# A change to a kernel

A Trainium2 kernel in Tile for eight cores. Each change is traced through the code before it is run; then its result is given, and at the end why.

## The inputs

From the reference program:

~~~python
D_MODEL = 1024
BATCH = 1
SEQ = 256
DEPTH = 1
DEC_BATCH = 1
DEC_SEQ = 256
PAST_LEN = 128
A_HEADS = 8
A_KV_HEADS = 2
A_GROUP = A_HEADS // A_KV_HEADS
A_HEAD_DIM = 64
A_WIDTH = A_HEADS * A_HEAD_DIM
A_KV_WIDTH = A_KV_HEADS * A_HEAD_DIM
WINDOW = 128
BLOCK = 128
ROPE_DIM = A_HEAD_DIM // 4
ROPE_THETA = 500000.0
M_HEADS = 4
M_HEAD_DIM = 128
M_WIDTH = M_HEADS * M_HEAD_DIM
M_CHUNK = 128
CONV_W = 3
OFF_AQ = 0
OFF_AK = OFF_AQ + A_WIDTH
OFF_AV = OFF_AK + A_KV_WIDTH
OFF_MQ = OFF_AV + A_KV_WIDTH
OFF_MK = OFF_MQ + M_WIDTH
OFF_MV = OFF_MK + M_WIDTH
OFF_MO = OFF_MV + M_WIDTH
OFF_MG = OFF_MO + M_WIDTH
OFF_BG = OFF_MG + 4 * M_HEADS
IN_TOTAL = OFF_BG + 2 * D_MODEL
N_GROUPS = 4
EXPERTS_PER_GROUP = 4
N_EXPERTS = N_GROUPS * EXPERTS_PER_GROUP
TOP_K = 2
D_EXPERT = 512
EPS = 1e-6
NEG_BIG = -1e30
F32 = jnp.float32
kernel_name = "hybrid_bidir_swa_mlstm_hmoe_encoder"
~~~

The reference program's inputs, by name, type and shape, before any split over the cores:

~~~text
x_prompt: bfloat16 [1, 256, 1024]
x_sample: bfloat16 [1, 256, 1024]
c_prompt: bfloat16 [1, 1024]
c_sample: bfloat16 [1, 1024]
ada_w: bfloat16 [1, 1024, 6144]
ada_b: bfloat16 [1, 6144]
norm1_g: bfloat16 [1, 1024]
w_in: bfloat16 [1, 1024, 4880]
conv_w: bfloat16 [1, 3, 1024]
m_gate_b: bfloat16 [1, 16]
attn_sink: bfloat16 [1, 8]
head_norm_g: bfloat16 [1, 512]
w_up_attn: bfloat16 [1, 512, 1024]
w_up_mlstm: bfloat16 [1, 512, 1024]
w_out: bfloat16 [1, 1024, 1024]
norm2_g: bfloat16 [1, 1024]
rg_w: bfloat16 [1, 1024, 4]
rg_b: bfloat16 [1, 4]
re_w: bfloat16 [1, 1024, 16]
re_b: bfloat16 [1, 16]
w_gate: bfloat16 [1, 16, 1024, 512]
w_up: bfloat16 [1, 16, 1024, 512]
w_down: bfloat16 [1, 16, 512, 1024]
final_norm_g: bfloat16 [1024]
~~~

## The kernel

This version passes the check below. Parts that the changes do not touch are left out, as marked.

~~~python
import contextlib
import numpy as np
import ml_dtypes
from concourse import mybir
import concourse.bass as bass
from concourse.libnrt import PhysicalAddress, get_dma_mask_from_physical, logical_to_physical_core_id
FP = mybir.dt.float32
BF = mybir.dt.bfloat16
ACT = mybir.ActivationFunctionType
OP = mybir.AluOpType
AX = mybir.AxisListType
GROUP = [list(range(8))]
EPS = 1e-6
CAP = 96
NPASS = -(-512 // CAP)
ET = mybir.EngineType
J4 = ("core_b", "hbm")
ALL = ("core_a", "core_b", "hbm")
def input_shard_spec():
    return {
        "attn_sink": (None, J4),
        "head_norm_g": (None, J4),
        "ada_w": (None, ALL, None),
        "c_prompt": (None, ALL),
        "c_sample": (None, ALL),
        "w_gate": (None, ALL, None, None),
        "w_up": (None, ALL, None, None),
        "w_down": (None, ALL, None, None),
    }
def _core_table():
    t = np.zeros((8, 128, 40), np.float32)
    for r in range(8):
        t[r, :, 0] = 1.0 if r // 4 == 0 else 0.0
        t[r, :, 1] = 1.0 if r // 4 == 1 else 0.0
        t[r, :, 2 + r % 4] = 1.0
        for e in range(2):
            t[r, :, 6 + 16 * e + 2 * r + e] = 1.0
    return t
def _const_f32():
# ... lines 40 to 45 left out
    for q in range(128):
        if d[q] < 8:
            cos[q] = np.cos(ang[d[q]])
            sin[q] = -np.sin(ang[d[q]])
        elif d[q] < 16:
            cos[q] = np.cos(ang[d[q] - 8])
            sin[q] = np.sin(ang[d[q] - 8])
    return np.concatenate([cos, sin], axis=1)
def _const_bf16():
    p = np.arange(128)[:, None]
    f = np.arange(128)[None, :]
    eye = (p == f).astype(np.float32)
    swap = np.zeros((128, 128), np.float32)
    for q in range(128):
        if q % 64 < 8:
            swap[q + 8, q] = 1.0
        elif q % 64 < 16:
            swap[q - 8, q] = 1.0
    mu = np.where(f > p, -1e30, 0.0)
    ml = np.where(f < p, -1e30, 0.0)
    same = (p // 64) == (f // 64)
    strict = ((p < f) & same).astype(np.float32)
    blk = same.astype(np.float32)
    iota = np.broadcast_to(f + 1, (128, 128)).astype(np.float32)
    return np.concatenate([eye, swap, mu, ml, strict, iota, blk], axis=1).astype(ml_dtypes.bfloat16)
def kernel(tc, ins, outs):
    nc = tc.nc
    V, S, G, T = nc.vector, nc.scalar, nc.gpsimd, nc.tensor
    tab_d = nc.inline_tensor(_core_table(), name="tab_core")
    cf_d = nc.inline_tensor(_const_f32(), name="tab_f32")
    cb_d = nc.inline_tensor(_const_bf16(), name="tab_bf16")
    dq = nc.sync
    w_in = ins["w_in"]
    with tc.sbuf_pool(name="sb", bufs=1) as sb, tc.psum_pool(name="ps", bufs=6) as pp:
        cnt = [0]
        def tile(shape, dt=FP, name=None):
            cnt[0] += 1
            return cur[0].tile(shape, dt, name=name or f"t{cnt[0]}", tag=f"g{cnt[0]}")
        cur = [sb]
        stack = []
        def phase(name):
            if stack:
                stack.pop().__exit__(None, None, None)
            if name is None:
                cur[0] = sb
                return
            cm = tc.sbuf_pool(name=name, bufs=1, reuse_waits="tile")
            cur[0] = cm.__enter__()
            stack.append(cm)
        def keep(shape, dt=FP, name=None, tag=None):
            cnt[0] += 1
            return sb.tile(shape, dt, name=name or f"t{cnt[0]}", tag=tag or f"g{cnt[0]}")
        def ps(shape=(128, 512), dt=FP):
            cnt[0] += 1
            return pp.tile(list(shape), dt, name=f"p{cnt[0]}", tag="ps")
        def ps2(shape=(128, 512), dt=FP):
            cnt[0] += 1
            return pp.tile(list(shape), dt, name=f"p{cnt[0]}", tag="ps2", bufs=2)
        def mm(out, lhsT, rhs, start, stop, **k):
            return T.matmul(out, lhsT, rhs, start=start, stop=stop, **k)
        def wsl(off, n):
            return w_in[0, :, off:off + n] if isinstance(off, int) else w_in[0, :, bass.ds(off, n)]
        def kp(ap):
            return ap.rearrange("(k p) c -> p k c", p=128)
        def bch(v):
            return v.unsqueeze(2).broadcast_to([128, 4, 64])
        pbm = tc.sbuf_pool(name="pb", bufs=1, reuse_waits="tile")
        pb = pbm.__enter__()
        def kbt(shape, dt=FP, name=None):
            cnt[0] += 1
            return pb.tile(shape, dt, name=name or f"t{cnt[0]}", tag=f"g{cnt[0]}")
        phase("p0")
        rows = kbt([56, 128], BF, "rows")
        rows2 = kbt([22, 128], BF, "rows2")
        tab = keep([128, 40], FP, "tab")
        cf = keep([128, 512], FP, "cf")
        cb = keep([128, 896], BF, "cb")
        xs = tile([128, 2, 1024], BF, "xs")
        c2 = tile([128, 2], BF, "c2")
        wada1 = tile([128, 2048], BF, "wada1")
        wada2 = keep([128, 4096], BF, "wada2", tag="w8c")
        WA = keep([128, 8, 512], BF, "WA", tag="w8b")
        WT = kbt([128, 8, 336], BF, "WT")
# ... lines 129 to 132 left out
        RW = keep([128, 8, 20], BF, "RW")
# ... lines 134 to 140 left out
        S.dma_start(out=c2[:, 1:2], in_=ins["c_sample"][0, :].rearrange("(p o) -> p o", o=1))
        S.preload_act_table_set("exp_and_others")
        dq.dma_start(out=c2[:, 0:1], in_=ins["c_prompt"][0, :].rearrange("(p o) -> p o", o=1))
        dq.dma_start(out=wada1[:], in_=ins["ada_w"][0, :, 0:2048])
        dq.dma_start(out=cb[:, 0:256], in_=cb_d[:, 0:256])
        pid = nc.partition_id()
        jj = pid % 4
        ss = pid // 4
        with tc.If(pid < 4) as arm:
            for t in range(2):
                dq.dma_start(out=xs[:, t], in_=ins["x_prompt"][0, 128 * t:128 * t + 128, :])
        with arm.Else():
            for t in range(2):
                dq.dma_start(out=xs[:, t], in_=ins["x_sample"][0, 128 * t:128 * t + 128, :])
        dq.dma_start(out=WA[:, 0:4, 256:384], in_=kp(w_in[0, 0:512, bass.ds(jj * 128 + 768, 128)]))
        dq.dma_start(out=rows[0:48, :], in_=ins["ada_b"][0, :].rearrange("(a b) -> a b", b=128))
        dq.dma_start(out=rows[48:56, :], in_=ins["norm1_g"][0, :].rearrange("(a b) -> a b", b=128))
        dq.dma_start(out=tab[:], in_=tab_d[bass.ds(pid, 1), :, :].rearrange("o p c -> (o p) c"))
        eyeb, swapb, MU, ML, strict, iota, blkb = [cb[:, 128 * i:128 * (i + 1)] for i in range(7)]
        ropec, ropes = cf[:, 0:256], cf[:, 256:512]
        s0, s1 = tab[:, 0:1], tab[:, 1:2]
        parts = [kbt([128, 2, 16], FP, "part0"), kbt([128, 2, 32], FP, "part1")]
        allps = [kbt([128, 8, 32], FP, "allp0"), kbt([128, 8, 64], FP, "allp1")]
        reds = [kbt([128, 16], FP, "red0"), kbt([128, 32], FP, "red1")]
        AGM = tc.collective(replica_groups=GROUP, shared_outs=[allps[0][:], allps[1][:]], sems=2)
# ... lines 166 to 168 left out
        one = keep([128, 1], FP, "one")
# ... lines 170 to 173 left out
        V.memset(mhalf[:], -0.5)
        othr = keep([128, NPASS - 1], FP, "othr")
        for i in range(1, NPASS):
            V.memset(othr[:, i - 1:i], float(CAP * i))
        ovj = keep([128, NPASS - 1], FP, "ovj")
        onesb = keep([128, 128], BF, "onesb")
        onesf = keep([128, 128], FP, "onesf")
        def warm(n, w=512):
            if n == 0:
                return
            p = ps([128, 512])
            for _ in range(n):
                mm(p[:, 0:w], wm[:, 0:128], wm[:, 0:w], True, True)
        GP = kbt([128, 2, 128], FP, "GP")
        G.memset(GP[:], 0.0)
# ... lines 189 to 197 left out
        G.memset(mgf[:], 0.0)
        mv = kbt([128, 2, 129], FP, "mv")
        G.memset(mv[:, :, 128:129], 1.0)
        eyef = keep([128, 128], FP, "eyef")
        G.tensor_copy(eyef[:], eyeb)
        G.memset(onesb[:], 1.0)
        G.memset(onesf[:], 1.0)
        swapf = kbt([128, 128], FP, "swapf")
        G.tensor_copy(swapf[:], swapb)
        warm(7)
        cc = tile([128, 2], FP)
        cex = tile([128, 2], FP)
        sil = tile([128, 2], FP)
        silb = keep([128, 4], BF)
        S.activation(cex[:], c2[:], ACT.Tanh, scale=0.5)
        S.preload_act_table_set("natural_log_exp_and_others")
        V.tensor_scalar(out=cc[:], in0=c2[:], scalar1=0.5, scalar2=None, op0=OP.mult)
        V.scalar_tensor_tensor(out=sil[:], in0=cex[:], scalar=1.0, in1=cc[:], op0=OP.add, op1=OP.mult)
        V.tensor_copy(silb[:, 0:2], sil[:])
        V.tensor_tensor(out=silb[:, 2:4], in0=sil[:], in1=silb[:, 0:2], op=OP.subtract)
        msel = keep([128, 6, 8], FP, "msel")
        cols = keep([128, 78], FP, "cols")
        def mod_send(W, idx):
            n = 16 if idx == 0 else 32
            pm = ps([128, n, 4])
            for m in range(n):
                mm(pm[:, m, :], W[:, 128 * m:128 * m + 128], silb[:], True, True)
            V.tensor_reduce(out=parts[idx][:], in_=pm[:].rearrange("p m (c s) -> p s m c", c=2), axis=AX.X, op=OP.add)
            inc = agm.remote_dma_broadcast_einops(allps[idx][:], parts[idx][:].rearrange("p a b -> p (a b)"), remote_sem=agm.sems[idx], repeat="R p f -> S p R f")
            agm.wait_inc(agm.sems[idx], inc, acquire=[allps[idx][:]])
        def mod_recv(idx):
            i0, i1 = ((0, 2), (2, 6))[idx]
            n = 8 * (i1 - i0)
            mo = msel[:, i0:i1, :].rearrange("p i k -> p (i k)")
            V.tensor_reduce(out=reds[idx][:], in_=allps[idx][:].rearrange("p r (s m) -> p m s r", s=2)[:, :, bass.ds(ss, 1), :].rearrange("p m s r -> p (m s) r"), axis=AX.X, op=OP.add)
            V.tensor_tensor(out=mo, in0=reds[idx][:], in1=cols[:, 8 * i0:8 * i1], op=OP.add)
        mod_send(wada1, 0)
        warm(4)
        V.tensor_copy(WA[0:1, 0, 384:385], parts[0][0:1, 0, 0:1])
        dq.dma_start(out=WA[:, 4:8, 256:384], in_=kp(w_in[0, 512:1024, bass.ds(jj * 128 + 768, 128)]))
        dq.dma_start(out=WA[:, :, 384:512], in_=kp(wsl(jj * 128 + 1280, 128)))
        dq.dma_start(out=WT[:, :, 64:192], in_=kp(wsl(jj * 128 + 1792, 128)))
        dq.dma_start(out=WT[:, :, 192:320], in_=kp(wsl(jj * 128 + 2304, 128)))
        dq.dma_start(out=WT[:, :, 0:64], in_=kp(wsl((jj // 2) * 64 + 640, 64)))
        dq.dma_start(out=WT[:, :, 320:336], in_=kp(wsl(2816, 16)))
        dq.dma_start(out=wada2[:, 0:2048], in_=ins["ada_w"][0, :, 2048:4096])
        dq.dma_start(out=wada2[:, 2048:4096], in_=ins["ada_w"][0, :, 4096:6144])
        dq.dma_start(out=rows2[16:19, :], in_=ins["conv_w"][0, :, bass.ds(jj * 128, 128)])
        dq.dma_start(out=rows2[19:22, :], in_=ins["conv_w"][0, :, bass.ds(jj * 128 + 512, 128)])
        dq.dma_start(out=rows2[0:8, :], in_=ins["norm2_g"][0, :].rearrange("(a b) -> a b", b=128))
        dq.dma_start(out=rows2[8:16, :], in_=ins["final_norm_g"][:].rearrange("(a b) -> a b", b=128))
        dq.dma_start(out=WA[:, :, 0:128], in_=kp(wsl(jj * 128, 128)))
        dq.dma_start(out=WA[:, :, 128:192], in_=kp(wsl((jj // 2) * 64 + 512, 64)))
        for g4 in range(4):
            dq.dma_start(out=mgb[32 * g4:32 * g4 + 1, :], in_=ins["m_gate_b"][0:1, bass.ds(jj + (0, 8, 4, 12)[g4], 1)])
        dq.dma_start(out=cf[:], in_=cf_d[:, :])
        dq.dma_start(out=cb[:, 256:896], in_=cb_d[:, 256:896])
        dq.dma_start(out=hngb[:], in_=ins["head_norm_g"][0:1, :].broadcast_to([128, 128]))
        dq.dma_start(out=sinkb[:], in_=ins["attn_sink"][0:1, :].broadcast_to([128, 2]))
        ssq = tile([128, 3], FP, "ssq")
        msq = tile([128, 2], FP, "msq")
        junk = tile([128, 2, 1024], BF, "junk")
        S.activation(junk[:, 0], xs[:, 0, :], ACT.Square, scale=1.0 / 32, accum_out=ssq[:, 0:1])
        S.activation(junk[:, 1, 640:], xs[:, 1, 640:], ACT.Square, scale=1.0 / 32, accum_out=ssq[:, 1:2])
        V.scalar_tensor_tensor(out=junk[:, 1, 0:640], in0=xs[:, 1, 0:640], scalar=1.0 / 1024, in1=xs[:, 1, 0:640], op0=OP.mult, op1=OP.mult, accum_out=ssq[:, 2:3])
        V.tensor_scalar(out=msq[:, 0:1], in0=ssq[:, 0:1], scalar1=EPS, scalar2=None, op0=OP.add)
        V.scalar_tensor_tensor(out=msq[:, 1:2], in0=ssq[:, 1:2], scalar=EPS, in1=ssq[:, 2:3], op0=OP.add, op1=OP.add)
        rs = tile([128, 2], FP, "rs")
        S.activation(rs[:], msq[:], ACT.Ln)
        S.activation(rs[:], rs[:], ACT.Exp, scale=-0.5)
        pr2 = ps([128, 96], BF)
        T.transpose(pr2[:, 0:56], rows[:], eyeb[0:56, 0:56])
        dh = tile([128, 2, 128], BF, "dh")
        dl = tile([128, 2, 128], BF, "dl")
        V.tensor_copy(cols[:, 0:56], pr2[:, 0:56])
        S.activation(dh[:, 1, :], eyeb, ACT.Copy, scale=rs[:, 1:2])
        S.preload_act_table_set("exp_and_others")
        V.tensor_scalar(out=dh[:, 0, :], in0=eyeb, scalar1=rs[:, 0:1], scalar2=None, op0=OP.mult)
# ... lines 276 to 291 left out
        V.scalar_tensor_tensor(out=a1[:], in0=msel[:, 1, :], scalar=1.0, in1=cols[:, 48:56], op0=OP.add, op1=OP.mult)
        sh1 = msel[:, 0, :]
        h32s = {}
        def gsrc(p):
            return p[:, bass.ds(jj + 320, 13)][:, 0:13:4].rearrange("p (d f) -> p d f", d=2)
        def h_aff(eng, out, k):
            src = pts[k // 2][:, k % 2, :]
            if eng is S:
                S.activation(out, src, ACT.Identity, scale=a1[:, k:k + 1], bias=sh1[:, k:k + 1])
            else:
                V.tensor_scalar(out=out, in0=src, scalar1=a1[:, k:k + 1], scalar2=sh1[:, k:k + 1], op0=OP.mult, op1=OP.add)
# ... lines 303 to 305 left out
        def eng_of(k):
            return S if k % 4 < 2 else V
        def h_lo(eng, k):
            eng.tensor_tensor(out=hL[:, k, :], in0=h32s[k][:], in1=hT[:, k, :], op=OP.subtract)
# ... lines 310 to 333 left out
        def pm_lo(k0, k1):
            for k in ks[k0:k1]:
                for p, W in ((pmq, WA[:, :, 256:384]), (pmk, WA[:, :, 384:512])):
                    mm(p[:], W[:, k, :], hL[:, k, :], False, k == 7)
# ... lines 338 to 348 left out
        dq.dma_start(out=rb[:, 0:4], in_=ins["rg_b"][0:1, :].broadcast_to([128, 4]))
        dq.dma_start(out=rb[:, 4:20], in_=ins["re_b"][0:1, :].broadcast_to([128, 16]))
        dq.dma_start(out=RW[:, :, 0:4], in_=kp(ins["rg_w"][0]))
        dq.dma_start(out=RW[:, :, 4:20], in_=kp(ins["re_w"][0]))
# ... lines 353 to 380 left out
        def proj_qk(i, k0, k1):
            for k in range(k0, k1):
                mm(pqk[i][:], WA[:, k, 128 * i:128 * i + 128], hT[:, k, :], k == 0, False)
                mm(pqk[i][:], WA[:, k, 128 * i:128 * i + 128], hL[:, k, :], False, k == 7)
            if k1 == 8:
                S.activation(qk32[:, i], pqk[i][:], ACT.Copy, scale=0.125 if i == 0 else 1.0)
                G.tensor_tensor(out=ro[:, i], in0=qk32[:, i], in1=ropec, op=OP.mult)
# ... lines 388 to 392 left out
        V.scalar_tensor_tensor(out=cacc[:], in0=csg[:], scalar=1.0, in1=cacc[:], op0=OP.add, op1=OP.mult)
        V.tensor_scalar(out=gf[0:1, :], in0=pg[64:65, :], scalar1=mgf[64:65], scalar2=None, op0=OP.add)
        ab = kbt([64, 256], FP)
        V.scalar_tensor_tensor(out=ab[:], in0=gf[:], scalar=-1.0, in1=gf[:], op0=OP.mult, op1=OP.max)
# ... lines 397 to 401 left out
        def swap_qk(i):
            prp[i] = ps([128, 256])
            mm(prp[i][:], swapf[:], qk32[:, i, :], True, True)
        def rope(i):
            V.tensor_tensor(out=rw[:, i], in0=prp[i][:], in1=ropes, op=OP.mult)
            V.tensor_tensor(out=ro[:, i], in0=ro[:, i], in1=rw[:, i], op=OP.add)
# ... lines 408 to 412 left out
        MM = kbt([64, 256], FP)
        V.scalar_tensor_tensor(out=lf[:], in0=gf[:], scalar=0.0, in1=ab[:], op0=OP.min, op1=OP.subtract)
        V.tensor_tensor_scan(out=Bc[:], data0=onesr[:], data1=lf[:], initial=0.0, op0=OP.mult, op1=OP.add)
        V.tensor_tensor(out=uu[:], in0=gi[:], in1=Bc[:], op=OP.subtract)
        G.tensor_copy(nu[0:1, 0], uu[0:1, :])
        G.tensor_copy(nu[32:33, 0], uu[32:33, ::-1])
        V.tensor_tensor_scan(out=MM[:], data0=onesr[:], data1=uu[:], initial=0.0, op0=OP.mult, op1=OP.max)
# ... lines 420 to 427 left out
        G.tensor_tensor(out=nu[0:1, 1], in0=MM[0:1, :], in1=Bc[0:1, :], op=OP.add)
        G.tensor_tensor(out=nu[32:33, 1], in0=MM[32:33, ::-1], in1=Bc[32:33, ::-1], op=OP.add)
# ... lines 430 to 437 left out
        G.tensor_scalar(out=og[:], in0=og[:], scalar1=1.0, scalar2=None, op0=OP.add)
# ... lines 439 to 443 left out
        def bg(m0, m1):
            for m in range(m0, m1):
                cl = 128 * (m % 8)
                for k in range(8):
                    for c in range(2):
                        mm(pbg[m // 8][:, m % 8, :], Wbg[m // 8][:, k, cl:cl + 128], ho[:, c, k, :], k == 0 and c == 0, k == 7 and c == 1)
        def bg_tanh(i):
            S.activation(bgt[:, 8 * i:8 * i + 8, :], pbg[i][:], ACT.Tanh, scale=0.5)
# ... lines 452 to 458 left out
        def o_gate(t):
            V.reciprocal(og[:, t], og[:, t])
            G.tensor_tensor(out=og[:, t], in0=og[:, t], in1=hngb[:], op=OP.mult)
# ... lines 462 to 468 left out
        for qb in range(2):
# ... lines 470 to 474 left out
            for d, s in order[2 * qb:2 * qb + 2]:
                lo, hi = rngs[d, s]
                mm(pD[d][:, s, 128 * s:128 * s + 128], eyeb, ML if d == 0 else MU, False, True)
                D = tile([128, 256], FP, f"D{d}{s}")
# ... lines 479 to 495 left out
        V.tensor_tensor(out=amax[:], in0=amax[:], in1=sinkf[:], op=OP.max)
        V.tensor_scalar(out=amax[:], in0=amax[:], scalar1=-1.0, scalar2=None, op0=OP.mult)
        V.tensor_copy(ucol[:, 1], pc[:, 1, :, ::32])
        V.tensor_tensor(out=den[:], in0=sinkf[:], in1=amax[:], op=OP.add)
        o_gate(0)
        o_gate(1)
        PP = []
        for qb in range(2):
            for h in range(2):
                c = 2 * qb + h
                P = tile([128, 256], FP)
# ... lines 507 to 530 left out
        V.scalar_tensor_tensor(out=dn[:], in0=dn[:], scalar=-1.0, in1=dn[:], op0=OP.mult, op1=OP.max)
        V.tensor_tensor(out=dn[:], in0=dn[:], in1=emt[:], op=OP.max)
        V.reciprocal(dn[:], dn[:])
        PT = tile([128, 2, 2, 256], FP, "PT")
# ... lines 535 to 550 left out
        V.tensor_tensor(out=den[:], in0=den[:], in1=asum[:], op=OP.add)
        V.reciprocal(den[:], den[:])
        bg(4, 6)
        at = tile([128, 2, 128], FP, "at")
# ... lines 555 to 559 left out
        def pay_out(src, c):
            s4 = src[:].rearrange("p (a b) -> p a b", a=4)
            py = pays[c]
            S.copy(py[:, bass.ds(ss * 4, 4), 0, :], s4)
            V.tensor_tensor(out=py[:, bass.ds(ss * 4, 4), 1, :], in0=s4, in1=py[:, bass.ds(ss * 4, 4), 0, :], op=OP.subtract)
            inc = a2a.remote_dma_broadcast_einops(rec[:, c].rearrange("p a b c -> p a (b c)"), py[:].rearrange("p a b c -> p a (b c)"),
                                                  remote_sem=a2a.sems[c], rearrange="R p S f -> S p R f")
            a2a.wait_inc(a2a.sems[c], inc, acquire=[rec[:, c]])
        for t in range(2):
            V.scalar_tensor_tensor(out=hms[:, t, :], in0=hms[:, t, :], scalar=hrs[:, t:t + 1], in1=og[:, t, :], op0=OP.mult, op1=OP.mult)
        V.tensor_tensor(out=at[:].rearrange("p b (h d) -> p (b h) d", h=2), in0=pOt[:].rearrange("p b (h d) -> p (b h) d", h=2),
                        in1=den[:].unsqueeze(2).broadcast_to([128, 4, 64]), op=OP.mult)
# ... lines 572 to 589 left out
        V.scalar_tensor_tensor(out=a2[:], in0=msel[:, 4, :], scalar=1.0, in1=cols[:, 56:64], op0=OP.add, op1=OP.mult)
        RWa = keep([128, 8, 20], FP, "RWa")
        V.tensor_tensor(out=RWa[:], in0=RW[:], in1=a2[:].unsqueeze(2).broadcast_to([128, 8, 20]), op=OP.mult)
        g1 = keep([128, 8], FP, "g1")
        V.tensor_scalar(out=g1[:], in0=msel[:, 2, :], scalar1=0.5, scalar2=None, op0=OP.mult)
        sh2, g2, fg = msel[:, 3, :], msel[:, 5, :], cols[:, 64:72]
        g2b = keep([128, 2, 8], FP, "g2b")
        V.tensor_reduce(out=g2b[:], in_=allps[1][:].rearrange("p r (s m) -> p s m r", s=2)[:, :, 24:32, :], axis=AX.X, op=OP.add)
        V.tensor_tensor(out=g2b[:], in0=g2b[:], in1=cols[:, 40:48].unsqueeze(1).broadcast_to([128, 2, 8]), op=OP.add)
        sh2d = keep([128, 8, 128], BF, "sh2d")
        shw = keep([128, 8, 20], FP, "shw")
        shs = keep([128, 20], FP, "shs")
        G.tensor_tensor(out=shw[:], in0=RW[:], in1=sh2.unsqueeze(2).broadcast_to([128, 8, 20]), op=OP.mult)
        for k in range(8):
            S.activation(sh2d[:, k, :], eyeb, ACT.Copy, scale=sh2[:, k:k + 1])
        V.tensor_reduce(out=shs[:], in_=shw[:].rearrange("p k c -> p c k"), axis=AX.X, op=OP.add)
        bg(14, 16)
        bg_tanh(1)
        S.preload_act_table_set("natural_log_exp_and_others")
        phase(None)
        pbm.__exit__(None, None, None)
        phase("p2")
        am = keep([128, 16, 256], BF, "am", tag="w8a")[:, 0:4, :].rearrange("p a (b c) -> p a b c", b=4)
        V.tensor_copy(am[:, :, 2:4], rec[:, 1, bass.ds(ss * 4, 4)])
        V.tensor_copy(am[:, :, 0:2], rec[:, 0, bass.ds(ss * 4, 4)])
        h2r = tile([128, 8, 512], BF, "h2r")
        dwr = tile([128, 8, 16], BF, "dwr")
        selr = tile([128, 8, 16], BF, "selr")
        AG2 = tc.collective(replica_groups=GROUP, shared_outs=[h2r[:], dwr[:], selr[:]], sems=6)
        ag2 = AG2.__enter__()
        Weg = keep([128, 2, 8, 512], BF, "Weg", tag="w16a")
        Weu = keep([128, 2, 8, 512], BF, "Weu", tag="w16b")
        def load_gu(e, W, nm_):
            for q in range(2):
                dq.dma_start(out=W[:, e, 4 * q:4 * q + 4], in_=kp(ins[nm_][0, e, 512 * q:512 * q + 512, :]))
        def load_down(e, q):
            dq.dma_start(out=Wed[:, e, 2 * q:2 * q + 2], in_=kp(ins["w_down"][0, e, 256 * q:256 * q + 256, :]))
# ... lines 627 to 632 left out
        def up(br, half):
            W = (Wua, Wum)[br]
            p = ps([128, 4, 64])
            for m in range(4):
                for k in range(4):
                    for c in range(2):
                        mm(p[:, m, :], W[:, k, 512 * half + 128 * m:512 * half + 128 * m + 128], am[:, k, 2 * br + c, :], k == 0 and c == 0, k == 3 and c == 1)
            return p
        def merge(br, half, p):
            hs = slice(4 * half, 4 * half + 4)
            dst = mg32 if br else mer
            V.scalar_tensor_tensor(out=dst[:, hs], in0=bgt[:, 8 * br + 4 * half:8 * br + 4 * half + 4, :], scalar=1.0, in1=p[:], op0=OP.add, op1=OP.mult)
        def merge2(half):
            hs = slice(4 * half, 4 * half + 4)
            V.tensor_tensor(out=mg32[:, hs], in0=mer[:, hs], in1=mg32[:, hs], op=OP.add)
            S.copy(mgs[:, 0, hs], mg32[:, hs])
            (G if half == 0 else V).tensor_tensor(out=mgs[:, 1, hs], in0=mg32[:, hs], in1=mgs[:, 0, hs], op=OP.subtract)
# ... lines 650 to 670 left out
        for k in range(8):
            h = k // 4
            mm(psr[64 * h:64 * h + 64, 128 * (k % 4):128 * (k % 4) + 128], onesb[:, 0:64], sh2d[:, k, :], True, True)
        sh2r = keep([128, 512], FP, "sh2r")
        S.copy(sh2r[:], psr[:])
        pw = [ps([128, 64]) for _ in range(4)]
        def w_out(m, k, c, start, stop):
            mm(pw[m][:], Wo[:, k, 128 * m:128 * m + 128], mgs[:, c, k, :], start, stop)
# ... lines 679 to 683 left out
        for m in range(4, 8):
            pw.append(ps([128, 64]))
            for k in range(8):
                for c in range(2):
                    w_out(m, k, c, k == 0 and c == 0, k == 7 and c == 1)
        plb = ps([128, 20])
        mm(plb[:], onesf[:], shs[:], True, True)
        lgb = keep([128, 20], FP, "lgb")
        for half in range(2):
            hs = slice(4 * half, 4 * half + 4)
            for m in range(4):
                k = 4 * half + m
                V.scalar_tensor_tensor(out=x1[:, k, :], in0=pw[k][:], scalar=g1[:, k:k + 1], in1=xT[:, k, :], op0=OP.mult, op1=OP.add)
            if half == 0:
                S.activation(sq[:, hs], x1[:, hs], ACT.Square)
                G.tensor_tensor(out=h2s[:, hs], in0=x1[:, hs], in1=bch(a2[:, hs]), op=OP.mult)
            else:
                for m in (4, 6):
                    S.activation(sq[:, m:m + 2], x1[:, m:m + 2], ACT.Square)
                for m, eng in ((4, G), (6, V)):
                    eng.tensor_tensor(out=h2s[:, m:m + 2], in0=x1[:, m:m + 2], in1=a2[:, m:m + 2].unsqueeze(2).broadcast_to([128, 2, 64]), op=OP.mult)
                V.tensor_tensor(out=lgb[:], in0=plb[:], in1=rb[:], op=OP.add)
        pss = ps([128, 1])
        plg = ps([128, 20])
        def h2_rows(half):
            for k in range(4 * half, 4 * half + 4):
                T.transpose(ptr[64 * half:64 * half + 64, 128 * (k % 4):128 * (k % 4) + 128], h2s[:, k, :], eyeb)
        for half in range(2):
            kr = range(4 * half, 4 * half + 4)
            def logits():
                for h in range(2):
                    for k in kr:
                        mm(plg[64 * h:64 * h + 64, :], x1[:, k, :], RWa[:, k, :], k == 0, k == 7)
# ... lines 717 to 729 left out
        def send_h2(c):
            cs = slice(128 * c, 128 * c + 128)
            V.scalar_tensor_tensor(out=pay2[:, cs], in0=ptr[:, cs], scalar=rs2[:, 0:1], in1=sh2r[:, cs], op0=OP.mult, op1=OP.add)
            inc = ag2.remote_dma_broadcast_einops(h2r[:, :, cs], pay2[:, cs], remote_sem=ag2.sems[c], repeat="R p f -> S p R f")
            ag2.wait_inc(ag2.sems[c], inc, acquire=[h2r[:, :, cs]])
        lg = tile([128, 20], FP, "lg")
        rt = tile([128, 8], FP, "rt")
        em = tile([128, 16], FP)
        top8 = tile([128, 8], FP)
        ex = tile([128, 16], FP)
        ge = tile([128, 4], FP)
        dm = tile([128, 4], FP)
        dg = tile([128, 4], FP)
        dw = tile([128, 16], FP)
        dwb = tile([128, 16], BF, "dwb")
        V.scalar_tensor_tensor(out=lg[:], in0=plg[:], scalar=rs2[:, 0:1], in1=lgb[:], op0=OP.mult, op1=OP.add)
        V.tensor_reduce(out=rt[:, 0:1], in_=lg[:, 0:4], axis=AX.X, op=OP.max)
        send_h2(0)
        def send_small(dst, src, i):
            inc = ag2.remote_dma_broadcast_einops(dst[:], src[:], remote_sem=ag2.sems[i], repeat="R p f -> S p R f")
            ag2.wait_inc(ag2.sems[i], inc, acquire=[dst[:]])
        sel = tile([128, 16], BF, "sel")
        V.tensor_scalar(out=dm[:], in0=lg[:, 0:4], scalar1=rt[:, 0:1], scalar2=-1e30, op0=OP.is_lt, op1=OP.mult)
        V.tensor_scalar(out=dg[:], in0=lg[:, 0:4], scalar1=rt[:, 0:1], scalar2=None, op0=OP.subtract)
        S.activation(ge[:], dg[:], ACT.Exp, accum_out=rt[:, 2:3])
        V.tensor_tensor(out=em[:].rearrange("p (g e) -> p g e", g=4), in0=lg[:, 4:20].rearrange("p (g e) -> p g e", g=4),
                        in1=dm[:].unsqueeze(2).broadcast_to([128, 4, 4]), op=OP.add)
        V.max(out=top8[:], in_=em[:])
        V.tensor_scalar(out=sel[:], in0=em[:], scalar1=top8[:, 1:2], scalar2=None, op0=OP.is_ge)
        send_small(selr, sel, 4)
        V.tensor_scalar(out=rt[:, 3:4], in0=top8[:, 0:1], scalar1=-1.0, scalar2=None, op0=OP.mult)
        S.activation(ex[:], em[:], ACT.Exp, bias=rt[:, 3:4])
        V.reciprocal(rt[:, 6:7], rt[:, 2:3])
        send_h2(1)
        send_h2(2)
        V.scalar_tensor_tensor(out=dw[:], in0=em[:], scalar=top8[:, 1:2], in1=ex[:], op0=OP.is_ge, op1=OP.mult, accum_out=rt[:, 4:5])
        send_h2(3)
        V.reciprocal(rt[:, 5:6], rt[:, 4:5])
        warm(8)
        NT = (24, 20, 20)
        NP = len(NT)
        toks = [slice(sum(NT[:i]), sum(NT[:i + 1])) for i in range(NP)]
        pay3_ = keep([128, 4096], BF, "pay3", tag="w8a")
        rec3_ = keep([128, 4096], BF, "rec3", tag="w8b")
        pay3 = [pay3_[:, 64 * t.start:64 * t.stop].rearrange("p (s k t) -> p s k t", s=8, k=8) for t in toks]
        rec3 = [rec3_[:, 64 * t.start:64 * t.stop].rearrange("p (s f) -> p s f", s=8) for t in toks]
        fins = [keep([2 * NT[i], 8, 512], BF, f"fin{i}", tag=("w8c", "w8d", "w8f")[i]) for i in range(NP)]
        payx = keep([128, 8, 8, 64], FP, "payx", tag="w16c")
        x1h = tile([128, 8, 64], BF, "x1h")
        def split_x1(eng):
            eng.tensor_copy(x1h[:], x1[:])
        selb = tile([128, 8, 2], BF, "selb")
        S.copy(selb[:], selr[:, :, bass.ds(pid * 2, 2)])
        ppos = ps([128, 8, 2])
        mm(ppos[:], strict, selr[:, :, bass.ds(pid * 2, 2)], True, False)
        for t in range(7):
            mm(ppos[:, t + 1:8, :], blkb, selr[:, t:t + 1, bass.ds(pid * 2, 2)].broadcast_to([128, 7 - t, 2]), False, t == 6)
        pos = tile([128, 8, 2], FP, "pos")
        V.scalar_tensor_tensor(out=pos[:], in0=ppos[:], scalar=1.0, in1=selb[:], op0=OP.add, op1=OP.mult)
        V.tensor_scalar(out=dwb[:], in0=dw[:], scalar1=rt[:, 5:6], scalar2=rt[:, 6:7], op0=OP.mult, op1=OP.mult)
        send_small(dwr, dwb, 5)
        AG2.__exit__(None, None, None)
        V.tensor_copy(Weg[0:1, 1, 0, 0:1], dwb[0:1, 0:1])
        load_gu(1, Weg, "w_gate")
        load_gu(1, Weu, "w_up")
        webf = tile([64, 8, 2], FP, "webf")
        S.copy(webf[:], dwr[0:64, :, bass.ds(pid * 2, 2)])
        load_down(0, 1)
        load_down(1, 0)
        load_down(1, 1)
        oh = tile([128, 8, 2, CAP], BF, "oh")
        gh = tile([128, 8, 2, CAP], BF, "gh")
        ohw = tile([64, 8, 2, CAP], BF, "ohw")
        ohT = tile([CAP, 2, 512], BF, "ohT")
        ye = tile([CAP, 2, 1024], BF, "ye")
        sgs = [tile([128, 4, CAP], FP, f"sg{e}") for e in range(2)]
        hes = [tile([128, 4, CAP], BF, f"he{e}") for e in range(2)]
        def one_hot_t(t, eng=None):
            for e in range(2):
                (eng or V).tensor_scalar(out=oh[:, t, e, :], in0=iota[:, 0:CAP], scalar1=pos[:, t, e:e + 1], scalar2=None, op0=OP.is_equal)
        def weigh(t):
            for e in range(2):
                if t < 4:
                    S.activation(ohw[:, t, e, :], oh[0:64, t, e, :], ACT.Copy, scale=webf[:, t, e:e + 1])
                else:
                    V.tensor_scalar(out=ohw[:, t, e, :], in0=iota[0:64, 0:CAP], scalar1=pos[0:64, t, e:e + 1], scalar2=webf[:, t, e:e + 1], op0=OP.is_equal, op1=OP.mult)
        def dispatch(between=None):
            acc = [[(ps2 if k == 0 else ps)([128, 2, CAP]) for h in range(2)] for k in range(4)]
            def gather(k, t):
                for h in range(2):
                    mm(acc[k][h][:], h2r[64 * h:64 * h + 64, t, 128 * k:128 * k + 128], oh[64 * h:64 * h + 64, t], t == 0, t == 7)
            for t in (6, 7):
                one_hot_t(t, G)
            for t in range(6):
                one_hot_t(t)
                if t == 5 and between:
                    between()
                if t < 1:
                    weigh(t)
                for k in range(2):
                    gather(k, t)
                if t:
                    gather(2, t - 1)
            for k in range(3):
                for t in (6, 7) if k < 2 else (5, 6, 7):
                    gather(k, t)
            for t in range(8):
                gather(3, t)
            for t in (4, 5):
                weigh(t)
            for k in range(4):
                V.tensor_copy(gh[:, k], acc[k][0][:])
                S.copy(gh[:, k + 4], acc[k][1][:])
            for t in (1, 2, 3, 6, 7):
                weigh(t)
        def slots():
            for e in range(2):
                p = ps([CAP, 512], BF)
                for t in range(8):
                    T.transpose(p[:, 64 * t:64 * t + 64], ohw[:, t, e, :], eyeb[0:64, 0:64])
                V.tensor_copy(ohT[:, e, :], p[:])
        def gate_up(e):
            pgt = ps([128, 4, CAP])
            put = ps([128, 4, CAP])
            def part(W, p, f, ks):
                for k in ks:
                    mm(p[:, f, :], W[:, e, k, 128 * f:128 * f + 128], gh[:, k, e, :], k == 0, k == 7)
            ks = (0, 4, 1, 5, 2, 6, 3, 7)
            if e == 0:
                for half in (ks[:6], ks[6:]):
                    for W, p in ((Weg, pgt), (Weu, put)):
                        part(W, p, 0, half)
            for W, p in ((Weg, pgt), (Weu, put)):
                for f in range(1 - e, 4):
                    part(W, p, f, ks)
            S.activation(sgs[e][:], pgt[:], ACT.Silu)
            V.tensor_tensor(out=hes[e][:], in0=sgs[e][:], in1=put[:], op=OP.mult)
        def down(e):
            for c in range(2):
                p = ps([CAP, 512])
                for f in range(4):
                    mm(p[:], hes[e][:, f, :], Wed[:, e, f, 512 * c:512 * c + 512], f == 0, f == 3)
                if c == 0:
                    V.tensor_copy(ye[:, e, 0:512], p[:])
                else:
                    S.copy(ye[:, e, 512:1024], p[:])
        def scatter(k, n=64, t0=0):
            p = ps([128, 8, n])
            for e in range(2):
                mm(p[:], ye[:, e, 128 * k:128 * k + 128], ohT[:, e, :].rearrange("p (s t) -> p s t", s=8)[:, :, t0:t0 + n], e == 0, e == 1)
            return p
        pct = ps([128, 16])
        for t in range(8):
            mm(pct[:], onesb[0:64, :], selr[0:64, t, :], t == 0, t == 7)
        cmax = tile([128, 1], FP, "cmax")
        cex_ = tile([128, 2], FP, "cextra")
        npi = tile([128, 1], mybir.dt.int32, "npi")
        dispatch(lambda: V.tensor_reduce(out=cmax[:], in_=pct[:], axis=AX.X, op=OP.max))
        A3 = tc.collective(replica_groups=GROUP, shared_outs=[rec3_[:], *[f[:] for f in fins]], sems=3 * NP)
        a3 = A3.__enter__()
        V.tensor_scalar(out=ovj[:], in0=othr[:], scalar1=cmax[:, 0:1], scalar2=None, op0=OP.is_lt)
        V.reduce_sum(out=cex_[:, 0:1], in_=ovj[:], axis=AX.X)
        V.tensor_copy(npi[:], cex_[:, 0:1])
        gate_up(0)
# ... lines 894 to 900 left out
        def send_back(i):
            inc = a3.remote_dma_broadcast_einops(rec3[i], pay3[i].rearrange("p s k t -> p s (k t)"), remote_sem=a3.sems[i], rearrange="R p S f -> S p R f")
            a3.wait_inc(a3.sems[i], inc, acquire=[rec3[i]])
        def gained(eng, i, k, src):
            eng.tensor_tensor(out=pay3[i][:, :, k, :].rearrange("p (a s) t -> p a s t", a=2), in0=src.rearrange("p (a s) t -> p a s t", a=2),
                              in1=g2b[:, :, k:k + 1].unsqueeze(3).broadcast_to([128, 2, 4, NT[i]]), op=OP.mult)
        def back():
            for i in range(NP):
                for k in range(8):
                    p = scatter(k, NT[i], toks[i].start)
                    if k in (2, 5, 7):
                        for s in range(2):
                            S.activation(pay3[i][:, 4 * s:4 * s + 4, k, :], p[:, 4 * s:4 * s + 4], ACT.Copy, scale=g2b[:, s, k:k + 1])
                    else:
                        gained(V, i, k, p[:])
                send_back(i)
# ... lines 917 to 920 left out
        def to_rank0():
            got = None
            for who in tc.SwitchCoreId([ET.Pool]):
                rank = who.logical % 8
                phys = [logical_to_physical_core_id(who.logical - rank + i, who.node_id_4 & 1, trn_type="TRN2") for i in range(8)]
                masks = [get_dma_mask_from_physical(p, phys[0]) for p in phys]
                pa = PhysicalAddress.from_phys(phys[0], node_id=who.node_id_4)
                got = [sum(bin(m).count("1") for m in masks[1:4]), sum(bin(m).count("1") for m in masks[4:])]
                for th in range(NP if rank else 0):
                    a3.remote_dma(fins[th][:, rank], fins[th][:, 0], remote_sem=a3.sems[NP + 2 * th + rank // 4], pid=pa.pnc, routing_id=pa.rid, dma_engine_mask=masks[rank])
            return got
        def final(direct=False):
            pfs, psq, pty = {}, {}, {}
            def add(th, dh):
                pf = pfs[th, dh] = ps([128, 4, NT[th]])
                n = 4 * NT[th]
                mm(pf[:], eyeb, x1h[:, 4 * dh:4 * dh + 4, toks[th]], True, False)
                for R in range(8):
                    mm(pf[:].rearrange("p d t -> p (d t)"), eyeb, rec3[th][:, R, n * dh:n * dh + n], False, R == 7)
            def squares(th, dh):
                pf = pfs[th, dh]
                S.activation(sqd[th][:, 4 * dh:4 * dh + 4].rearrange("p m (t e) -> p m t e", e=2), pf[:].unsqueeze(3).broadcast_to([128, 4, NT[th], 2]), ACT.Square)
            def gains(th, dh):
                pf = pfs[th, dh]
                V.tensor_tensor(out=yb[th][:, :, :, dh], in0=pf[:], in1=fg[:, 4 * dh:4 * dh + 4].unsqueeze(2).broadcast_to([128, 4, NT[th]]), op=OP.mult)
            def rms(th, dh):
                if not dh:
                    psq[th] = ps2([2 * NT[th], 1])
                for k in range(4 * dh, 4 * dh + 4):
                    mm(psq[th][:], sqd[th][:, k], onesb[:, 0:1], k == 0, k == 7)
            def log(th):
                S.activation(rs3[0:2 * NT[th], th:th + 1], psq[th][:], ACT.Ln, scale=1.0 / 1024, bias=epsc[0:2 * NT[th], 0:1])
            def root(th):
                r = rs3[0:2 * NT[th], th:th + 1]
                S.activation(r, r, ACT.Exp, scale=-0.5)
            def turn(th):
                pty[th] = [ps([2 * NT[th], 256], BF) for _ in range(2)]
                for m in range(4):
                    T.transpose(pty[th][m // 2][:, 128 * (m % 2):128 * (m % 2) + 128], yb[th][:, m].rearrange("p t h -> p (t h)"), eyeb)
            def rows(th):
                r = rs3[0:2 * NT[th], th:th + 1]
                row = fins[th][:, 0] if direct else pay4[th][:]
                V.tensor_scalar(out=row[:, 0:256], in0=pty[th][0][:], scalar1=r, scalar2=None, op0=OP.mult)
                S.activation(row[:, 256:512], pty[th][1][:], ACT.Copy, scale=r)
                if not direct:
                    inc = a3.remote_dma_broadcast_einops(fins[th][:], row, remote_sem=a3.sems[NP + 2 * th], repeat="R p f -> S p R f")
                    a3.wait_inc(a3.sems[NP + 2 * th], inc, acquire=[fins[th][:]])
# ... lines 968 to 1001 left out
            def store(th, q):
                dq.dma_start(out=outs[q][0].rearrange("(r t) (h c) -> t h r c", t=64, h=2)[toks[th]].rearrange("t h r c -> (t h) r c"),
                             in_=fins[th][:, 4 * q:4 * q + 4])
# ... lines 1005 to 1040 left out
~~~

## The check

Each version is built for the chip and then run in the instruction-level simulator with its race detector on. The run must end, and the outputs must be finite and agree with the reference within bounds. A version can fail by a data race, a semaphore race, a deadlock, NaN or inf, wrong values, a read of memory that it has not written, or a refusal by the build. The simulator fills memory that was never written with NaN and refuses most reads of bytes that still belong to an earlier tile. Tile gives a tile its slot at its first write; tiles of one tag take their slots in the order in which the code first writes them, while other ready work may be reordered; a deadlock over slots is found when the kernel is built.

## Change 1, to the kernel above

~~~diff
--- before.py
+++ after.py
@@ -11,6 +11,7 @@
 AX = mybir.AxisListType
 GROUP = [list(range(8))]
 EPS = 1e-6
+MARK = 1024.0
 CAP = 96
 NPASS = -(-512 // CAP)
 ET = mybir.EngineType
@@ -64,10 +65,9 @@
     mu = np.where(f > p, -1e30, 0.0)
     ml = np.where(f < p, -1e30, 0.0)
     same = (p // 64) == (f // 64)
-    strict = ((p < f) & same).astype(np.float32)
-    blk = same.astype(np.float32)
+    strict = (p < f % 64).astype(np.float32) + MARK * (p == f % 64)
     iota = np.broadcast_to(f + 1, (128, 128)).astype(np.float32)
-    return np.concatenate([eye, swap, mu, ml, strict, iota, blk], axis=1).astype(ml_dtypes.bfloat16)
+    return np.concatenate([eye, swap, mu, ml, strict, iota], axis=1).astype(ml_dtypes.bfloat16)
 def kernel(tc, ins, outs):
     nc = tc.nc
     V, S, G, T = nc.vector, nc.scalar, nc.gpsimd, nc.tensor
@@ -119,7 +119,7 @@
         rows2 = kbt([22, 128], BF, "rows2")
         tab = keep([128, 40], FP, "tab")
         cf = keep([128, 512], FP, "cf")
-        cb = keep([128, 896], BF, "cb")
+        cb = keep([128, 768], BF, "cb")
         xs = tile([128, 2, 1024], BF, "xs")
         c2 = tile([128, 2], BF, "c2")
         wada1 = tile([128, 2048], BF, "wada1")
@@ -156,7 +156,7 @@
         dq.dma_start(out=rows[0:48, :], in_=ins["ada_b"][0, :].rearrange("(a b) -> a b", b=128))
         dq.dma_start(out=rows[48:56, :], in_=ins["norm1_g"][0, :].rearrange("(a b) -> a b", b=128))
         dq.dma_start(out=tab[:], in_=tab_d[bass.ds(pid, 1), :, :].rearrange("o p c -> (o p) c"))
-        eyeb, swapb, MU, ML, strict, iota, blkb = [cb[:, 128 * i:128 * (i + 1)] for i in range(7)]
+        eyeb, swapb, MU, ML, strict, iota = [cb[:, 128 * i:128 * (i + 1)] for i in range(6)]
         ropec, ropes = cf[:, 0:256], cf[:, 256:512]
         s0, s1 = tab[:, 0:1], tab[:, 1:2]
         parts = [kbt([128, 2, 16], FP, "part0"), kbt([128, 2, 32], FP, "part1")]
@@ -177,7 +177,6 @@
             V.memset(othr[:, i - 1:i], float(CAP * i))
         ovj = keep([128, NPASS - 1], FP, "ovj")
         onesb = keep([128, 128], BF, "onesb")
-        onesf = keep([128, 128], FP, "onesf")
         def warm(n, w=512):
             if n == 0:
                 return
@@ -201,7 +200,6 @@
         eyef = keep([128, 128], FP, "eyef")
         G.tensor_copy(eyef[:], eyeb)
         G.memset(onesb[:], 1.0)
-        G.memset(onesf[:], 1.0)
         swapf = kbt([128, 128], FP, "swapf")
         G.tensor_copy(swapf[:], swapb)
         warm(7)
@@ -251,7 +249,7 @@
         for g4 in range(4):
             dq.dma_start(out=mgb[32 * g4:32 * g4 + 1, :], in_=ins["m_gate_b"][0:1, bass.ds(jj + (0, 8, 4, 12)[g4], 1)])
         dq.dma_start(out=cf[:], in_=cf_d[:, :])
-        dq.dma_start(out=cb[:, 256:896], in_=cb_d[:, 256:896])
+        dq.dma_start(out=cb[:, 256:768], in_=cb_d[:, 256:768])
         dq.dma_start(out=hngb[:], in_=ins["head_norm_g"][0:1, :].broadcast_to([128, 128]))
         dq.dma_start(out=sinkb[:], in_=ins["attn_sink"][0:1, :].broadcast_to([128, 2]))
         ssq = tile([128, 3], FP, "ssq")
@@ -612,9 +610,12 @@
         am = keep([128, 16, 256], BF, "am", tag="w8a")[:, 0:4, :].rearrange("p a (b c) -> p a b c", b=4)
         V.tensor_copy(am[:, :, 2:4], rec[:, 1, bass.ds(ss * 4, 4)])
         V.tensor_copy(am[:, :, 0:2], rec[:, 0, bass.ds(ss * 4, 4)])
+        shh = keep([128, 2, 20], BF, "shh")
+        V.tensor_copy(shh[:, 0], shs[:])
+        V.tensor_tensor(out=shh[:, 1], in0=shs[:], in1=shh[:, 0], op=OP.subtract)
         h2r = tile([128, 8, 512], BF, "h2r")
         dwr = tile([128, 8, 16], BF, "dwr")
-        selr = tile([128, 8, 16], BF, "selr")
+        selr = tile([64, 8, 16], BF, "selr")
         AG2 = tc.collective(replica_groups=GROUP, shared_outs=[h2r[:], dwr[:], selr[:]], sems=6)
         ag2 = AG2.__enter__()
         Weg = keep([128, 2, 8, 512], BF, "Weg", tag="w16a")
@@ -687,7 +688,8 @@
                 for c in range(2):
                     w_out(m, k, c, k == 0 and c == 0, k == 7 and c == 1)
         plb = ps([128, 20])
-        mm(plb[:], onesf[:], shs[:], True, True)
+        for c in range(2):
+            mm(plb[:], onesb[:], shh[:, c], c == 0, c == 1)
         lgb = keep([128, 20], FP, "lgb")
         for half in range(2):
             hs = slice(4 * half, 4 * half + 4)
@@ -748,14 +750,14 @@
         def send_small(dst, src, i):
             inc = ag2.remote_dma_broadcast_einops(dst[:], src[:], remote_sem=ag2.sems[i], repeat="R p f -> S p R f")
             ag2.wait_inc(ag2.sems[i], inc, acquire=[dst[:]])
-        sel = tile([128, 16], BF, "sel")
+        sel = tile([64, 16], BF, "sel")
         V.tensor_scalar(out=dm[:], in0=lg[:, 0:4], scalar1=rt[:, 0:1], scalar2=-1e30, op0=OP.is_lt, op1=OP.mult)
         V.tensor_scalar(out=dg[:], in0=lg[:, 0:4], scalar1=rt[:, 0:1], scalar2=None, op0=OP.subtract)
         S.activation(ge[:], dg[:], ACT.Exp, accum_out=rt[:, 2:3])
         V.tensor_tensor(out=em[:].rearrange("p (g e) -> p g e", g=4), in0=lg[:, 4:20].rearrange("p (g e) -> p g e", g=4),
                         in1=dm[:].unsqueeze(2).broadcast_to([128, 4, 4]), op=OP.add)
         V.max(out=top8[:], in_=em[:])
-        V.tensor_scalar(out=sel[:], in0=em[:], scalar1=top8[:, 1:2], scalar2=None, op0=OP.is_ge)
+        V.tensor_scalar(out=sel[:], in0=em[0:64, :], scalar1=top8[0:64, 1:2], scalar2=None, op0=OP.is_ge)
         send_small(selr, sel, 4)
         V.tensor_scalar(out=rt[:, 3:4], in0=top8[:, 0:1], scalar1=-1.0, scalar2=None, op0=OP.mult)
         S.activation(ex[:], em[:], ACT.Exp, bias=rt[:, 3:4])
@@ -765,6 +767,9 @@
         V.scalar_tensor_tensor(out=dw[:], in0=em[:], scalar=top8[:, 1:2], in1=ex[:], op0=OP.is_ge, op1=OP.mult, accum_out=rt[:, 4:5])
         send_h2(3)
         V.reciprocal(rt[:, 5:6], rt[:, 4:5])
+        V.tensor_scalar(out=dwb[:], in0=dw[:], scalar1=rt[:, 5:6], scalar2=rt[:, 6:7], op0=OP.mult, op1=OP.mult)
+        send_small(dwr, dwb, 5)
+        AG2.__exit__(None, None, None)
         warm(8)
         NT = (24, 20, 20)
         NP = len(NT)
@@ -778,28 +783,29 @@
         x1h = tile([128, 8, 64], BF, "x1h")
         def split_x1(eng):
             eng.tensor_copy(x1h[:], x1[:])
-        selb = tile([128, 8, 2], BF, "selb")
+        selb = tile([64, 8, 2], BF, "selb")
         S.copy(selb[:], selr[:, :, bass.ds(pid * 2, 2)])
+        webf = tile([128, 4, 2], FP, "webf")
+        posf = tile([128, 4, 2], FP, "posf")
+        def paired(ap, h):
+            return ap[64 * h:64 * h + 64].rearrange("p (j h) e -> p j h e", h=2)[:, :, h]
+        for h in range(2):
+            S.copy(webf[64 * h:64 * h + 64], paired(dwr, h)[:, :, bass.ds(pid * 2, 2)])
         ppos = ps([128, 8, 2])
-        mm(ppos[:], strict, selr[:, :, bass.ds(pid * 2, 2)], True, False)
+        mm(ppos[:], strict[0:64, :], selb[:], True, False)
         for t in range(7):
-            mm(ppos[:, t + 1:8, :], blkb, selr[:, t:t + 1, bass.ds(pid * 2, 2)].broadcast_to([128, 7 - t, 2]), False, t == 6)
+            mm(ppos[:, t + 1:8, :], onesb[0:64, :], selb[:, t:t + 1, :].broadcast_to([64, 7 - t, 2]), False, t == 6)
         pos = tile([128, 8, 2], FP, "pos")
-        V.scalar_tensor_tensor(out=pos[:], in0=ppos[:], scalar=1.0, in1=selb[:], op0=OP.add, op1=OP.mult)
-        V.tensor_scalar(out=dwb[:], in0=dw[:], scalar1=rt[:, 5:6], scalar2=rt[:, 6:7], op0=OP.mult, op1=OP.mult)
-        send_small(dwr, dwb, 5)
-        AG2.__exit__(None, None, None)
+        V.tensor_scalar(out=pos[:], in0=ppos[:], scalar1=1.0 - MARK, scalar2=None, op0=OP.add)
         V.tensor_copy(Weg[0:1, 1, 0, 0:1], dwb[0:1, 0:1])
         load_gu(1, Weg, "w_gate")
         load_gu(1, Weu, "w_up")
-        webf = tile([64, 8, 2], FP, "webf")
-        S.copy(webf[:], dwr[0:64, :, bass.ds(pid * 2, 2)])
         load_down(0, 1)
         load_down(1, 0)
         load_down(1, 1)
         oh = tile([128, 8, 2, CAP], BF, "oh")
         gh = tile([128, 8, 2, CAP], BF, "gh")
-        ohw = tile([64, 8, 2, CAP], BF, "ohw")
+        ohw = tile([128, 4, 2, CAP], BF, "ohw")
         ohT = tile([CAP, 2, 512], BF, "ohT")
         ye = tile([CAP, 2, 1024], BF, "ye")
         sgs = [tile([128, 4, CAP], FP, f"sg{e}") for e in range(2)]
@@ -807,12 +813,9 @@
         def one_hot_t(t, eng=None):
             for e in range(2):
                 (eng or V).tensor_scalar(out=oh[:, t, e, :], in0=iota[:, 0:CAP], scalar1=pos[:, t, e:e + 1], scalar2=None, op0=OP.is_equal)
-        def weigh(t):
+        def weigh(j):
             for e in range(2):
-                if t < 4:
-                    S.activation(ohw[:, t, e, :], oh[0:64, t, e, :], ACT.Copy, scale=webf[:, t, e:e + 1])
-                else:
-                    V.tensor_scalar(out=ohw[:, t, e, :], in0=iota[0:64, 0:CAP], scalar1=pos[0:64, t, e:e + 1], scalar2=webf[:, t, e:e + 1], op0=OP.is_equal, op1=OP.mult)
+                V.tensor_scalar(out=ohw[:, j, e, :], in0=iota[:, 0:CAP], scalar1=posf[:, j, e:e + 1], scalar2=webf[:, j, e:e + 1], op0=OP.is_equal, op1=OP.mult)
         def dispatch(between=None):
             acc = [[(ps2 if k == 0 else ps)([128, 2, CAP]) for h in range(2)] for k in range(4)]
             def gather(k, t):
@@ -824,8 +827,6 @@
                 one_hot_t(t)
                 if t == 5 and between:
                     between()
-                if t < 1:
-                    weigh(t)
                 for k in range(2):
                     gather(k, t)
                 if t:
@@ -835,18 +836,21 @@
                     gather(k, t)
             for t in range(8):
                 gather(3, t)
-            for t in (4, 5):
-                weigh(t)
+            for h in range(2):
+                V.tensor_copy(posf[64 * h:64 * h + 64], paired(pos, h))
+            for j in (0, 1):
+                weigh(j)
             for k in range(4):
                 V.tensor_copy(gh[:, k], acc[k][0][:])
                 S.copy(gh[:, k + 4], acc[k][1][:])
-            for t in (1, 2, 3, 6, 7):
-                weigh(t)
+            for j in (2, 3):
+                weigh(j)
         def slots():
             for e in range(2):
                 p = ps([CAP, 512], BF)
                 for t in range(8):
-                    T.transpose(p[:, 64 * t:64 * t + 64], ohw[:, t, e, :], eyeb[0:64, 0:64])
+                    hs = slice(64 * (t % 2), 64 * (t % 2) + 64)
+                    T.transpose(p[:, 64 * t:64 * t + 64], ohw[hs, t // 2, e, :], eyeb[hs, hs])
                 V.tensor_copy(ohT[:, e, :], p[:])
         def gate_up(e):
             pgt = ps([128, 4, CAP])
@@ -880,7 +884,7 @@
             return p
         pct = ps([128, 16])
         for t in range(8):
-            mm(pct[:], onesb[0:64, :], selr[0:64, t, :], t == 0, t == 7)
+            mm(pct[:], onesb[0:64, :], selr[:, t, :], t == 0, t == 7)
         cmax = tile([128, 1], FP, "cmax")
         cex_ = tile([128, 2], FP, "cextra")
         npi = tile([128, 1], mybir.dt.int32, "npi")
~~~

### Trace

1. The hunks in order.
 - `MARK = 1024.0` is new. `strict` becomes `(p < f % 64) + MARK * (p == f % 64)`, and `blk` is dropped from the table.
 - `cb` goes from 896 to 768 columns. The unpack goes from 7 to 6 pieces, and the second load becomes 256:768.
 - `onesf` and its memset are removed.
 - `shh` [128,2,20] bf16 is added, written by two V instructions.
 - `selr` and `sel` shrink to 64 partitions.
 - `plb` becomes two bf16 matmuls.
 - `dwb`, `send_small(dwr, dwb, 5)` and `AG2.__exit__` move ahead of `warm(8)`.
 - `selb` has 64 partitions. `webf` becomes [128,4,2], and `posf` and `paired` are new.
 - `ppos` contracts over 64 rows, and `pos` becomes one add.
 - `ohw` becomes [128,4,2,CAP]. `weigh` takes a pair index, and its calls move.
 - `slots` transposes from partition half `t % 2`. `pct` reads `selr[:, t, :]`.

2. Constants. `np.concatenate([eye, swap, mu, ml, strict, iota], axis=1)` is 6×128 = 768 columns, equal to `cb` and to the loads 0:256 plus 256:768. Piece 4 is `strict` and piece 5 is `iota`, in the order of the unpack. 1024 is a power of two and exact in bf16. No printed line still reads `blkb` or `onesf`; the omitted lines cannot be checked for them.

3. Do positions stay right? `mm(ppos[:], strict[0:64, :], selb[:], True, False)` gives, at output partition f, the count of selected p < f%64, plus 1024 if token f%64 is selected. For t=0, `onesb[0:64, :]` with `selb[:, 0:1, :].broadcast_to([64, 7, 2])` adds block 0's total to columns 1..7. At t=3 it reaches columns 4..7. At t=6 it reaches column 7 and stops.
 The start matmul covers all 16 columns, so later ones accumulate on set bits. With `1.0 - MARK`, a selected token gets rank+1, between 1 and 512. An unselected one gets at most 512+1-1024 = -511, which never equals an `iota` value of 1..96. fp32 holds all of these exactly, and partitions 64..127 repeat 0..63 through f%64. Any further pass that subtracts multiples of CAP keeps unselected values negative; those loop lines are left out. The values are correct.

4. `selr` on 64 partitions. `sel` is written from `em[0:64, :]` with `top8[0:64, 1:2]`, and sent with matching `p` = 64. `fins` are also shared outputs of fewer than 128 partitions, so the shape is not a new kind. Readers are `selb` ([64,8,2] from [64,8,2]) and `pct` (`onesb[0:64, :]` against 64 rows). No printed reader wants partitions 64..127 of `selr`.

5. The moved send. Does `dwb` have its inputs? `dw` and `rt[:, 4:5]` come from the `accum_out` instruction, `rt[:, 5:6]` from the reciprocal just above, and `rt[:, 6:7]` from earlier. `dwb` is allocated before `lg` is used. Semaphore 5 remains `dwr`'s alone, and 0..3 and 4 are untouched, so no wait can be met by another increment.
 The waits with `acquire=` are issued before `AG2.__exit__`. `S.copy(selb[:], ...)` now follows the exit, as `h2r` reads in `gather` already did. An ACT stall on `dwr` cannot close a cycle: nothing that feeds any core's `dwb` comes after the `webf` copies.

6. `webf` and `posf`. `paired(dwr, h)` is [64,8,16] → [64,4,2,16] → [64,4,16], and the slice leaves [64,4,2] with t = 2j+h. Input and output both start at partition 64h. `dwr` on 64..127 holds the same tokens as on 0..63, because `plg` is filled for `h in range(2)` from the same `x1`. `posf` is written inside `dispatch`, both halves, before `weigh(0)`, and the four `weigh` calls fill j = 0..3, hence all of `ohw`. The two pointer scalars are both fp32. All 128 partitions are written before `slots`.

7. `plb`. `shh[:, 0]` is the bf16 of `shs`, and `shh[:, 1]` the rounded remainder, so the pair loses roughly 2^-17 of relative value. `shs` is a `keep` tile and survives `phase(None)`. Operands are both bf16 and legal. This is close enough for router logits, barring a near tie.

8. `slots`. For each e there is one `p = ps([CAP, 512], BF)`: 512×2 = 1024 bytes, inside one 2 KiB bank, partitions 0..95. The loop:
 - t=0: `hs` = 0:64, input `ohw[0:64, 0, e, :]`, identity `eyeb[0:64, 0:64]`, output columns 0:64.
 - t=1: `hs` = 64:128, input `ohw[64:128, 0, e, :]`, identity `eyeb[64:128, 64:128]`, columns 64:128.
 - t=4: `hs` = 0:64, j=2, columns 256:320.
 - t=7: `hs` = 64:128, j=3, columns 448:512.
 The identity block on the diagonal is a true identity, each run is even and 4-byte aligned, and token block t is stored at j = t//2, half t%2. The arithmetic is right.

9. Which part of the array runs each transpose? The Trainium skill's TensorE page takes the row position from the operands' start partition in SBUF. So even t uses rows 0..63 and odd t rows 64..127: two different row tiles, alternating through eight consecutive TensorE instructions. In the earlier version every one used `ohw[:, t, e, :]` on 64 partitions and `eyeb[0:64, 0:64]`, one row tile throughout.

10. Does anything order t=0 against t=1? Both are TensorE writes to disjoint columns of the same tile `p`, so only queue order stands between them. The TensorE page says matmuls on different row groups run concurrently, starting about 4 ns apart, though ends keep program order. The PSUM page of the Trainium skill says different row tiles may not access one bank at the same time, that software must synchronise them, and that two such writes of one tiling mode into one bank × quadrant raise `PSUM_COLLISION`. Disjoint columns do not help, since the conflict is by bank and quadrant.
 Here the bank is shared, and quadrants 0..2 are written by both. Tile's own ordering gives two TensorE instructions queue order only, which is not enough across row tiles. No semaphore is awaited between them in the printed loop.

11. Does the surrounding code treat this elsewhere? `gather` also reads `h2r[64 * h:64 * h + 64, ...]` from both halves, but writes `acc[k][h]`, a separate PSUM tile per half, so its row tiles never share a bank. `psr` and `ptr` split the output partitions while contracting over all 128 rows; those are column tiles. `slots` is therefore the one printed place with two row tiles in a single bank.

12. Weighing. Positions, weights, shapes, the moved send and the bf16 split hold up. The fault is in `slots`: adjacent transposes from rows 0..63 and 64..127 write the same bank × quadrants with nothing between them, on every schedule that keeps that loop's order. The forecast is a PSUM bank conflict reported as a data race, before any output value is compared. The remaining doubt is whether the detector treats transposes across row tiles as conflicting.

Verdict before the run: it fails with a data race (chance of passing: 15 in 100).

### Result

The version failed with a data race.

~~~text
concourse.bass_interp.WorkerRaceCondition: Worker process crashed during simulation: 1 (exit code 1), 2 (exit code 1), 3 (exit code 1), 4 (exit code 1), 5 (exit code 1), 6 (exit code 1), 7 (exit code 1), 8 (exit code 1)
Worker 1 raised bass_rust.PsumBankConflict: PSUM bank conflict (core 0): PE WRITE(p237_1718) and the earlier PE WRITE(p237_1718) both use PSUM bank 2, partitions 0-31, and nothing orders them: the earlier instruction is PE instruction #1878 and engine PE is only synchronized with PE instructions through #1748. PSUM collision: two Tensor Engine matmuls from different row tiles (stationary operands at SBUF partitions 0 and 64, tiling mode 64x128) write the same PSUM bank quadrant (partitions 0-95 and 0-95) without ordering. The PE array runs different row tiles of one tiling mode concurrently; o [cut]
Prior Instruction I-1719 :  PE Matmult out=[dt.bfloat16@p237_1718_set:[[512, 96], [1, 64]]] in=[dt.bfloat16@cb_110_set:[[768, 64], [1, 64]], dt.bfloat16@ohw_1519_set:[[768, 64], [1, 96]]] start_tensor_calc=True stop_tensor_calc=True is_transpose=True tile_size=(64, 128) tile_position=(0, 0) ldweights=False  layer=timed_kernel
Current Instruction I-1720 :  PE Matmult out=[dt.bfloat16@p237_1718_set+64:[[512, 96], [1, 64]]] in=[dt.bfloat16@cb_110_set+49216:[[768, 64], [1, 64]], dt.bfloat16@ohw_1519_set+49152:[[768, 64], [1, 96]]] start_tensor_calc=True stop_tensor_calc=True is_transpose=True tile_size=(64, 128) tile_position=(64, 0) ldweights=False  layer=timed_kernel
Prior Instruction Traceback:
File "kernel.py", line 898, in kernel
slots()
File "kernel.py", line 853, in slots
T.transpose(p[:, 64 * t:64 * t + 64], ohw[hs, t // 2, e, :], eyeb[hs, hs])
~~~

## Trying a fix

Step 10 found it: the message's I-1719 and I-1720, at tile_position (0, 0) and (64, 0), are transposes t=0 and t=1 into p237_1718, bank 2, both on partitions 0-95. One repair is a separate PSUM tile per row tile, evacuated separately; `gather` already separates them.

~~~diff
--- before.py
+++ after.py
@@ -848,9 +848,10 @@
         def slots():
             for e in range(2):
-                p = ps([CAP, 512], BF)
-                for t in range(8):
-                    hs = slice(64 * (t % 2), 64 * (t % 2) + 64)
-                    T.transpose(p[:, 64 * t:64 * t + 64], ohw[hs, t // 2, e, :], eyeb[hs, hs])
-                V.tensor_copy(ohT[:, e, :], p[:])
+                for h in range(2):
+                    hs = slice(64 * h, 64 * h + 64)
+                    p = ps([CAP, 256], BF)
+                    for j in range(4):
+                        T.transpose(p[:, 64 * j:64 * j + 64], ohw[hs, j, e, :], eyeb[hs, hs])
+                    V.tensor_copy(ohT[:, e, :].rearrange("p (j h t) -> p h j t", j=4, h=2)[:, h], p[:].rearrange("p (j t) -> p j t", j=4))
         def gate_up(e):
             pgt = ps([128, 4, CAP])
~~~

Each tile now receives one row tile only, and reuse of its bank waits for the copy that empties it. Block t = 2j+h still lands at columns 64t of `ohT`. Each half is copied before the next tile is needed, so the loop itself requires no more live `ps` slots. The remaining risk is a later fault that the early stop hid, likely in left-out overflow lines or in router values near a tie. Chance of passing: 85 in 100.

The patched version passed the check.

The pass confirms that one PSUM tile per row tile removes the conflict, and that no later fault was hidden on the paths that ran; the patched version was not run on a chip. It is a cure: each bank now takes transposes from one row half, and reuse of a slot waits for its copy. The pairing in `ohw` stays; `slots()` pays with four PSUM tiles and four copies, where it had two of each. Transposing `ohw[:, j, e, :]` whole against `eyeb` would also mend it.

## Why change 1 failed

The deciding rule comes from the PSUM and TensorE pages of the Trainium skill: different row tiles of one tiling mode run concurrently and may not write one bank × quadrant unordered, and disjoint columns do not help. Before change 1, `eyeb[0:64, 0:64]` served every block, so there was one row tile. A chip would probably be harmed too: the PSUM page reports error 1004, or silently wrong sums where each matmul writes only one or two columns, measured for TensorE writes from different row tiles; that transposes, which are matmuls in transpose mode, behave alike is inferred.

The trace in hindsight. Steps 8 to 10 decided it, and they hold. Step 11 correctly separated `gather`, which writes a tile per half.

Step 12's doubt, whether the detector treats transposes across row tiles as conflicting, is settled by the message: both instructions carry `is_transpose=True`. The pass of the patched version also bears out, in the simulator, steps 3 to 7 on positions, the moved send, `paired` and the `plb` split. Step 3's remark on further passes rested on lines left out.

To carry over. When a change moves a TensorE operand of fewer than 128 rows to alternating start partitions, list the row tile of each instruction and check that no two different ones of one tiling mode write the same PSUM bank and quadrant with only queue order between them.
